# A change to a kernel

A Trainium2 kernel in raw Bass. Each change is traced through the code before it is run; then its result is given, and at the end why.

## The inputs

From the reference program:

~~~python
D_MODEL = 1024
BATCH = 1
SEQ = 512
DEPTH = 2
HEAD_DIM = 128
RET_HEADS = D_MODEL // (2 * HEAD_DIM)
RET_DK = HEAD_DIM
RET_DV = HEAD_DIM
HGRN_HEADS = D_MODEL // (2 * HEAD_DIM)
HGRN_DK = HEAD_DIM
HGRN_DV = HEAD_DIM
RET_WIDTH = RET_HEADS * RET_DV
HGRN_WIDTH = HGRN_HEADS * HGRN_DV
MIX_WIDTH = RET_WIDTH + HGRN_WIDTH
RET_QK_W = RET_HEADS * RET_DK
HGRN_QK_W = HGRN_HEADS * HGRN_DK
SPLIT_SIZES = (RET_QK_W, RET_QK_W, RET_WIDTH, RET_WIDTH,
               HGRN_QK_W, HGRN_QK_W, HGRN_WIDTH, HGRN_WIDTH)
IN_COLS = sum(SPLIT_SIZES)
D_FF = 2816
CONV_WIDTH = 3
CHUNK = 64
ROPE_BASE = 10000.0
EPS = 1e-6
N_MOD = 6
PLE_DIM = 256
HEAD_DIM_2 = 64
N_Q_HEADS = 16
N_KV_HEADS = 4
Q_PER_KV = N_Q_HEADS // N_KV_HEADS
WINDOW = 128
BLOCK = 128
ROPE_THETA = 10000.0
ATT_Q = N_Q_HEADS * HEAD_DIM_2
ATT_KV = N_KV_HEADS * HEAD_DIM_2
RW_HEADS = 16
RW_HEAD = 64
RW_DIM = RW_HEADS * RW_HEAD
DECAY_RANK = 64
ICLR_RANK = 64
GATE_RANK = 160
FFN_DIM = 2816
CONV_W = 3
def setup_inputs(seed=0):
    out = dict(first_inputs(seed))
    for name, value in second_inputs(seed + 1).items():
        if name != "x":
            out[name + "_2"] = value
    return out
def setup_inputs(seed=0):
    import zlib
    import numpy as np
    out = dict(_drawn_inputs(seed))
    spreads = {}
    factors = {'ret_norm_w': 6.259,
     'hgrn_norm_w': 5.295,
     'hgrn_lb_logits': 8.0,
     'norm2_w': 2.92,
     'conv_b': 8.0,
     'att_sinks_2': 4.739,
     'rw_gn_b_2': 4.947,
     'conv_b_2': 4.929}
    for name, (base, spread) in spreads.items():
        noise = np.random.default_rng([zlib.crc32(name.encode()), seed]).standard_normal(out[name].shape)
        drawn = base * np.exp(spread * noise) if base else spread * noise
        out[name] = __import__('jax').numpy.asarray(drawn.astype(out[name].dtype))
    for name, factor in factors.items():
        out[name] = (out[name] * factor).astype(out[name].dtype)
    return out
~~~

## The kernel

This version passes the check below. Parts that the changes do not touch are left out, as marked.

~~~python
from contextlib import ExitStack
import numpy as np
import concourse.bass as bass
from concourse import mybir
F32 = mybir.dt.float32
F32R = mybir.dt.float32r
I32 = mybir.dt.int32
ALU = mybir.AluOpType
ACT = mybir.ActivationFunctionType
AX = mybir.AxisListType
P = 128
D = 1024
S = 512
KD = D // P
DEPTH = 2
EPS = 1e-6
# ... lines 17 to 23 stand in the diff
        self.free = [sem(f"{name}_free{r}") for r in range(readers)]
        self.depth = depth
        self.claimed = self.made = 0
        self.got = [0] * readers
# ... lines 28 to 37 left out
    def get(self, eng, r=0):
# ... lines 39 to 44 left out
class Steps:
    def __init__(self, eng, own):
        self.eng, self.own, self.count, self.last = eng, own, 0, None
    def do(self, ins, signal=None):
        if signal is None:
            self.count += 1
            signal = (self.own, self.count)
        ins.then_inc(signal[0], 1)
        self.last = signal
        return signal
    def settle(self):
        if self.last is not None:
            self.eng.wait_ge(*self.last)
class Scope:
    def __init__(self, nc, ctx, tag):
        self.nc, self.ctx, self.tag, self.sems = nc, ctx, tag, []
    def sb(self, name, shape, dt=F32):
        return self.ctx.enter_context(self.nc.sbuf_tensor(f"{self.tag}_{name}", shape, dt))
    def ps(self, name, shape):
        return self.ctx.enter_context(self.nc.psum_tensor(f"{self.tag}_{name}", shape, F32))
    def sem(self, name):
        s = self.ctx.enter_context(self.nc.semaphore(f"{self.tag}_{name}"))
        self.sems.append(s)
        return s
    def flow(self, name, depth, readers=1):
        return Flow(self.sem, name, depth, readers)
    def clear(self):
        nc = self.nc
        engines = (nc.gpsimd, nc.vector, nc.scalar, nc.tensor, nc.sync)
        for i, s in enumerate(self.sems):
# ... lines 75 to 115 stand in the diff
        for k in range(ks):
# ... lines 117 to 119 left out
            pe.matmul(out, self.hi[:, s, a], hh[:, k0 + k, :], start=first and k == 0, stop=False)
            pe.matmul(out, self.hi[:, s, a], hl[:, k0 + k, :], start=False, stop=False)
            mm = pe.matmul(out, self.lo[:, s, a], hh[:, k0 + k, :], start=False, stop=last and k == ks - 1)
            if k == ks - 1:
                mm.then_inc(self.used, 1)
            yield k
    def project(self, pe, out, hh, hl, k0=0, first=True, last=True, between=None, ready=None):
        for k in self.blocks(pe, out, hh, hl, k0, first, last, ready):
            if between is not None:
                between(k)
    def project_tokens(self, pe, outs, hh, hl, u, cols, ready=None):
# ... lines 131 to 141 left out
        mm.then_inc(self.used, 1)
class Norm:
    def __init__(self, sc, h_hi, h_lo, sq, xn, h, acc, rstd):
        self.sq, self.xn, self.h, self.acc, self.rstd = sq, xn, h, acc, rstd
        self.hh, self.hl = h_hi, h_lo
        self.f_sq = sc.flow("norm_sq", 2)
        self.f_sum = sc.flow("norm_sum", 1)
        self.f_acc = sc.flow("norm_acc", 1)
        self.f_rstd = sc.flow("norm_rstd", 1)
        self.f_xn = sc.flow("norm_xn", 2)
        self.f_h = sc.flow("norm_h", 2)
        self.f_hi = sc.flow("norm_hi", KD)
        self.f_lo = sc.flow("norm_lo", KD)
# ... lines 155 to 165 left out
    def act_affine(self, st, scale, shift):
        for k in range(KD):
# ... lines 168 to 170 left out
            st.do(st.eng.activation(self.h[:, b, :], self.xn[:, b, :], ACT.Identity,
                                    scale=scale[:, k:k + 1], bias=bias), self.f_h.put())
# ... lines 173 to 184 left out
    def dve_normalise(self, st, x):
        self.f_rstd.get(st.eng)
        for k in range(KD + 1):
# ... lines 188 to 192 left out
            if k >= 1:
# ... lines 194 to 201 stand in the diff
                                       ALU.subtract), (self.f_h.free[0], k + 1))
# ... lines 203 to 208 left out
class Ada:
    def __init__(self, sc, bank, c_act, ones, units, slots=2):
        self.SLOTS = slots
        self.units, self.bank, self.c_act, self.ones = units, bank, c_act, ones
        self.raw = sc.sb("ada_raw", [P, self.SLOTS, D])
        self.rows = sc.sb("ada_rows", [P, 2, P])
        self.loaded = [sc.sem(f"ada_loaded{i}") for i in range(self.SLOTS)]
        self.scaled, self.summed, self.used = sc.sem("ada_scaled"), sc.sem("ada_summed"), sc.sem("ada_used")
        self.at = 0
    def load(self, sp, n):
        if n >= self.SLOTS:
            sp.wait_ge(self.summed, n - self.SLOTS + 1)
        sp.dma_start(self.raw[:, n % self.SLOTS, :], self.units[n]).then_inc(self.loaded[n % self.SLOTS], 16)
    def scale(self, st, n):
        s = n % self.SLOTS
        st.eng.wait_ge(self.loaded[s], 16 * (n // self.SLOTS + 1))
        w = self.raw[:, s, :].rearrange("p (k m) -> p k m", k=KD)
        c = self.c_act[:, :].unsqueeze(2).broadcast_to([P, KD, P])
        st.do(st.eng.tensor_tensor(w, w, c, ALU.mult), (self.scaled, n + 1))
    def add(self, st, n):
        st.eng.wait_ge(self.scaled, n + 1)
        if n >= 2:
            st.eng.wait_ge(self.used, n - 1)
        w = self.raw[:, n % self.SLOTS, :].rearrange("p (k m) -> p m k", k=KD)
        st.do(st.eng.tensor_reduce(self.rows[:, n % 2, :], w, AX.X, ALU.add), (self.summed, n + 1))
    def product(self, pe):
# ... lines 235 to 238 left out
        mm.then_inc(self.used, 1)
A_COLS = {"norm1": 8, "norm2": 8, "ret_w": 4, "hgrn_w": 4, "lb0": 4, "lb1": 4, "lsel": 1, "ada_b": 32, "ada_b_next": 16,
          "conv0": KF, "conv1": KF, "conv2": KF, "conv_b": KF}
RW = 1024
# ... lines 243 to 245 left out
def offsets(cols):
    at, out = 0, {}
# ... lines 248 to 255 left out
def prologue(nc, io, keep):
    with ExitStack() as ctx:
        sc = Scope(nc, ctx, "pro")
        bank = sc.ps("bank", [P, 512])
        ada = Ada(sc, bank, keep["c_act"], keep["ones"], [io["ada_first"][n] for n in range(16)], slots=8)
# ... lines 261 to 264 left out
        with nc.Block() as block:
# ... lines 266 to 276 left out
            def _(act):
                act.wait_ge(in_, 64)
                act.activation(e[:, :], keep["c_raw"][:, :], ACT.Exp, scale=-1.0).then_inc(sig, 1)
            @block.vector
            def _(dve):
# ... lines 282 to 291 left out
                for n in range(16):
                    ada.add(st, n)
                dve.wait_ge(ada.used, 16)
                st.do(dve.tensor_tensor(keep["mod_pre"][:, :], bank[:, 0:16], par[:, :], ALU.add))
            @block.gpsimd
            def _(pool):
                st = Steps(pool, pool_own)
                pool.wait_ge(c_made, 1)
                for n in range(16):
                    ada.scale(st, n)
            @block.tensor
            def _(pe):
                for _ in range(16):
                    ada.product(pe)
# ... lines 306 to 312 stand in the diff
        hh, hl = sc.sb("h_hi", [P, KD, S], F32R), sc.sb("h_lo", [P, KD, S], F32R)
        mh, ml = sc.sb("m_hi", [P, KD, S], F32R), sc.sb("m_lo", [P, KD, S], F32R)
        units = [(io["a_wv"][l, g, u], D) for g in range(2) for u in range(4)]
# ... lines 316 to 322 stand in the diff
        masks = sc.sb("masks", [P, LEVELS, P], I32)
        reset = sc.sb("reset", [P, S])
        scale1 = sc.sb("scale1", [P, KD])
        raw, sw = sc.sb("raw", [P, 2, S]), sc.sb("sw", [P, 2, S])
# ... lines 327 to 347 left out
        par_in, const_in = sc.sem("par_in"), sc.sem("const_in")
        par_made = sc.sem("par_made")
# ... lines 350 to 365 left out
        own_a, own_v, own_p = sc.sem("act_own"), sc.sem("dve_own"), sc.sem("pool_own")
        def ada_at(k):
            return k * 3 // 4
# ... lines 369 to 372 left out
        with nc.Block() as block:
            @block.sync
# ... lines 375 to 381 stand in the diff
                        sp.dma_start(decay[:, :, :], io["a_decay"]).then_inc(const_in, 16)
                        sp.dma_start(masks[:, :, :], io["a_masks"]).then_inc(const_in, 16)
                        sp.dma_start(reset[:, :], io["a_reset"]).then_inc(const_in, 16)
                    for k in range(32):
                        if 8 + ada_at(k) + 2 == n:
                            ada.load(sp, k)
            @block.gpsimd
# ... lines 389 to 398 stand in the diff
                st = Steps(act, own_a)
                def silu_parts(i, dst):
                    st.settle()
                    st.do(act.activation(dst, banks[i % 2][:, :], ACT.Copy))
# ... lines 403 to 405 left out
                    st.do(act.activation(sg[:, :], banks[i % 2][:, :], ACT.Tanh, scale=0.5), (p_free, i + 1))
                    st.settle()
                    st.do(act.activation(sg[:, :], sg[:, :], ACT.Identity, scale=0.5, bias=keep["eps"][:, 3:4]),
# ... lines 409 to 451 left out
                act.wait_ge(par_made, 1)
# ... lines 453 to 455 left out
                for n in range(8):
                    ws.high(st, n + 1)
                    if n % 4 == 3:
                        act.wait_ge(ws.used, n + 1)
# ... lines 460 to 463 left out
                for G in range(9):
                    J = G - 1
                    for u in range(3):
# ... lines 467 to 488 left out
                        act.wait_ge(ws.used, 8 + i + 1)
# ... lines 490 to 493 left out
                        elif G < 4:
# ... lines 495 to 499 left out
                            act.dma_start(sw[0:64, u, :], raw[64:128, u, :]).then_inc(sw_in[u], 16)
                            act.dma_start(sw[64:128, u, :], raw[0:64, u, :]).then_inc(sw_in[u], 16)
                        elif u == 0:
# ... lines 503 to 507 left out
                            if h == 0:
                                act.wait_ge(par_made, 2)
# ... lines 510 to 520 left out
            def _(pe):
# ... lines 522 to 545 left out
                def values(h):
                    at = [0, 512, 896, 1152]
# ... lines 548 to 665 left out
            def mask_scores(st, h):
# ... lines 667 to 669 left out
                at = [0, 512, 896, 1152]
                for j in range(4):
# ... lines 672 to 674 left out
                    src = banks[2 + j][:, 0:n] if j < 3 else banks[4][:, 256:384]
# ... lines 676 to 741 left out
            def keep_level(st, h, li):
# ... lines 743 to 745 left out
                src = banks[2 + f % 2][:, :].rearrange("p (c i) -> p c i", c=4)
# ... lines 747 to 771 left out
            def _(dve):
                st = Steps(dve, own_v)
                norm.dve_sums(st)
                dve.wait_ge(par_in, 16)
# ... lines 776 to 783 left out
                dve.wait_ge(const_in, 80)
# ... lines 785 to 836 left out
                dve.wait_ge(ada.used, 32)
                st.settle()
                st.do(dve.tensor_tensor(keep["mod"][:, :], banks[7][:, 0:32], cols("ada_b"), ALU.add))
                for n in range(KD):
                    dve.wait_ge(ws.used, first_out + n + 1)
# ... lines 842 to 844 left out
                                                   op0=ALU.mult, op1=ALU.add), (y_free, n + 1))
# ... lines 846 to 852 stand in the diff
        hh, hl = sc.sb("h_hi", [P, KD, S], F32R), sc.sb("h_lo", [P, KD, S], F32R)
# ... lines 854 to 860 stand in the diff
        scale2 = sc.sb("scale2", [P, KD])
        norm = Norm(sc, hh, hl, conv, y, sc.sb("nh", [P, 2, S]), sc.sb("nacc", [P, S]), sc.sb("nrstd", [P, S]))
        par_in, par_made = sc.sem("par_in"), sc.sem("par_made")
        a_made, conv_made, silu_made, y_made, v_free = (sc.sem("a_made"), sc.sem("conv_made"), sc.sem("silu_made"),
                                                        sc.sem("y_made"), sc.sem("v_free"))
        lo_made, out_free = sc.sem("y_lo_made"), sc.sem("out_free")
        own_a, own_v, own_p = sc.sem("act_own"), sc.sem("dve_own"), sc.sem("pool_own")
        def col(name, i):
            return par[:, A_AT[name][0] + i:A_AT[name][0] + i + 1]
        with nc.Block() as block:
            @block.sync
# ... lines 872 to 888 stand in the diff
                norm.act_sums(st, x, banks[6], keep["eps"][:, 0:1], ws)
                act.wait_ge(par_made, 1)
                norm.act_affine(st, scale2, keep["mod"][:, KD:2 * KD])
                for j in range(KF + 1):
                    if j < KF:
                        for u in range(2):
                            ws.high(st, 2 * j + u + 1 if 2 * j + u + 1 < 2 * KF else 0)
                        act.wait_ge(ws.used, 2 * j + 1)
# ... lines 897 to 899 left out
                        st.do(act.activation(a_in[:, j % 2, 2:S + 2], banks[j % 2][:, :], ACT.Copy), (a_made, j + 1))
# ... lines 901 to 925 left out
            def _(dve):
                st = Steps(dve, own_v)
                norm.dve_sums(st)
                dve.wait_ge(par_in, 16)
# ... lines 930 to 937 left out
                for j in range(KF + 1):
# ... lines 939 to 951 left out
                    if j >= 1:
                        i = j - 1
                        dve.wait_ge(silu_made, j)
                        dve.wait_ge(ws.used, 2 * j)
# ... lines 956 to 963 left out
                dve.wait_ge(ada.used, 16)
# ... lines 965 to 967 left out
                for n in range(KD):
                    dve.wait_ge(ws.used, 2 * KF + 3 * (n + 1))
# ... lines 970 to 982 left out
C = 64
NC = S // C
INV_LEVELS = (2, 4, 8, 16, 32)
def rope_tables(nc, io, keep):
    with ExitStack() as ctx:
        sc = Scope(nc, ctx, "rt")
# ... lines 989 to 993 left out
        hi = np.float32(6.28125)
        mid = np.float32(np.round((two_pi - float(hi)) * 2.0 ** 20) / 2.0 ** 20)
        low = np.float32(two_pi - float(hi) - float(mid))
# ... lines 997 to 1031 left out
def sigmoid_steps(st, dst, src, signal, half, bias=0.0, free=None):
    act = st.eng
    st.settle()
    st.do(act.activation(dst, src, ACT.Tanh, scale=0.5, bias=bias), free)
    st.settle()
    st.do(act.activation(dst, dst, ACT.Identity, scale=0.5, bias=half), signal)
def b_columns(par):
    def col(name, i):
        return par[:, B_AT[name][0] + i:B_AT[name][0] + i + 1]
# ... lines 1041 to 1047 stand in the diff
        par = sc.sb("par", [P, B_N])
        oh, ol = sc.sb("o_hi", [P, KD, S], F32R), sc.sb("o_lo", [P, KD, S], F32R)
# ... lines 1050 to 1056 stand in the diff
        s = sc.sb("s", [P, 3, 1024])
# ... lines 1058 to 1060 left out
        mx, nmx, es, den = (sc.sb("mx", [P, 3, 4]), sc.sb("nmx", [P, 3, 4]), sc.sb("es", [P, 3, 4]),
                            sc.sb("den", [P, 3, 4]))
        acc, rstd = sc.sb("acc", [P, S]), sc.sb("rstd", [P, S])
        norm = Norm(sc, hh, hl, raw, sw, rot, acc, rstd)
        par_in, const_in, par_made = sc.sem("par_in"), sc.sem("const_in"), sc.sem("par_made")
# ... lines 1066 to 1071 left out
        own_a, own_v, own_p = sc.sem("own_a"), sc.sem("own_v"), sc.sem("own_p")
        slot_unit = [4 + 2 + t // 2 for t in range(20)]
        T = 16
        with nc.Block() as block:
            @block.sync
# ... lines 1077 to 1083 stand in the diff
            @block.gpsimd
# ... lines 1085 to 1092 stand in the diff
                def exps(t):
# ... lines 1094 to 1101 left out
                def keep_transposed(t):
# ... lines 1103 to 1105 left out
                    for i in range(2):
                        st.settle()
                        st.do(act.activation(pt[:, t % 3, 512 * i:512 * (i + 1)], banks[4 + i][:, :], ACT.Copy),
# ... lines 1109 to 1120 left out
                act.wait_ge(par_in, 16)
                norm.act_affine(st, par[:, B_AT["norm_mix_pre"][0]:B_AT["norm_mix_pre"][1]], None)
                nr = 0
                for n in range(20):
# ... lines 1125 to 1128 left out
                    act.wait_ge(ws.used, n + 1)
# ... lines 1130 to 1217 left out
            def _(dve):
# ... lines 1219 to 1263 left out
                dve.wait_ge(const_in, 32)
# ... lines 1265 to 1284 left out
                for m in range(8):
                    dve.wait_ge(ws.used, 20 + m + 1)
                    dve.wait_ge(ga_made, m + 1)
                    st.settle()
                    st.do(dve.tensor_tensor(mixed[:, m, :], mixed[:, m, :], banks[2 + m % 2][:, :], ALU.mult),
                          (y_free, m + 1))
# ... lines 1291 to 1304 stand in the diff
        e0, e1, kn, yq = sc.sb("e0", [P, S]), sc.sb("e1", [P, S]), sc.sb("kn", [P, S]), sc.sb("yq", [P, S])
        gg, bonus = sc.sb("gg", [P, 2, S]), sc.sb("bonus", [P, 2, S])
        wa, gd = sc.sb("wa", [P, S]), sc.sb("gd", [P, 2, S])
        lr, g2 = sc.sb("lr", [P, 2, P]), sc.sb("g2", [P, 2, 2, P])
        halves = sc.sb("halves", [P, 16])
        at_, rt = sc.sb("at", [P, 2, S]), sc.sb("rt", [P, 2, S])
# ... lines 1311 to 1313 left out
        ec = sc.sb("ec", [P, 2, NC])
# ... lines 1315 to 1321 stand in the diff
        wa_made, gd_made, lr_made, g_made = sc.sem("wa_made"), sc.sem("gd_made"), sc.sem("lr_made"), sc.sem("g_made")
# ... lines 1323 to 1335 left out
        own_a, own_v, own_p = sc.sem("own_a"), sc.sem("own_v"), sc.sem("own_p")
# ... lines 1337 to 1349 left out
        def read(name, p):
            e = place[name, p]
            return readers[order[e]], order[:e + 1].count(order[e])
# ... lines 1353 to 1359 left out
        with nc.Block() as block:
            @block.sync
# ... lines 1362 to 1368 stand in the diff
                        sp.dma_start(reset[:, :], io["b_reset"]).then_inc(const_in, 16)
                    if n >= 2 and (n - 2) % 3 == 0 and (n - 2) // 3 < PAIRS:
# ... lines 1371 to 1383 stand in the diff
                    e = place[name, p]
                    if e >= 2:
                        who = order[e - 2]
                        pe.wait_ge(readers[who], order[:e - 1].count(who))
# ... lines 1388 to 1424 left out
                for n in range(3):
                    ws.project(pe, claim("low", n), hh, hl)
                ws.project(pe, claim("k", 0), hh, hl)
                for p in range(PAIRS + 1):
                    steps = iter(range(24))
                    def chain_on(count=1):
                        if p:
                            for _ in range(count):
                                chain(p - 1, next(steps))
                    if p == PAIRS:
                        chain_on(24)
# ... lines 1436 to 1442 stand in the diff
                        chain_on()
                        ws.project(pe, claim("r", p), hh, hl, between=lambda k: chain_on(1 + (k == 3)))
# ... lines 1445 to 1447 left out
                        ws.project(pe, claim("v", p), hh, hl, between=lambda k: chain_on(1 + (k in (2, 5))))
# ... lines 1449 to 1451 left out
                        pe.matmul(out, g2[:, p % 2, 0, :], gd[:, 0, :], start=True, stop=False)
                        chain_on()
                        pe.matmul(out, g2[:, p % 2, 1, :], gd[:, 1, :], start=False, stop=True).then_inc(g_made, 1)
# ... lines 1455 to 1507 left out
            def _(act):
                st = Steps(act, own_a)
                def copy_out(name, p, f, n):
                    act.wait_ge(ws.used, n + 1)
# ... lines 1512 to 1528 left out
                act.wait_ge(par_made, 1)
# ... lines 1530 to 1538 left out
                for p in range(PAIRS + 1):
# ... lines 1540 to 1589 left out
                    if p < PAIRS:
                        for j, dst in enumerate((vt, bt, ktt)):
                            act.wait_ge(tr_made, 3 * p + j + 1)
                            for i in range(4):
                                g, h = i // 2, i % 2
                                src = banks[4 - 2 * (j % 2) + g][0:C, :].rearrange("p (c h k) -> p c h k", c=4, h=2)[:, :, h, :]
# ... lines 1596 to 1608 left out
            def _(dve):
                st = Steps(dve, own_v)
                def do(ins, signal=None):
                    st.do(ins, signal)
                    st.settle()
# ... lines 1614 to 1632 left out
                dve.wait_ge(par_in, 16)
# ... lines 1634 to 1641 left out
                dve.wait_ge(const_in, 48)
# ... lines 1643 to 1743 left out
class PostNorm:
    def __init__(self, sc, y, sq, acc, rstd):
        self.y, self.sq, self.acc, self.rstd = y, sq, acc, rstd
        self.sq_made, self.sq_used = sc.sem("pn_sq_made"), sc.sem("pn_sq_used")
        self.sum_made, self.rstd_made = sc.sem("pn_sum_made"), sc.sem("pn_rstd_made")
# ... lines 1749 to 1771 left out
    def pe(self, pe, bank, ones):
        pe.wait_ge(self.sq_used, KD)
# ... lines 1774 to 1780 stand in the diff
        par = sc.sb("par", [P, B_N])
        units = []
# ... lines 1783 to 1789 stand in the diff
        acc, rstd = sc.sb("acc", [P, S]), sc.sb("rstd", [P, S])
        pn = PostNorm(sc, y_all, sq, acc, rstd)
        par_in, sig_made, g_free, y_free = sc.sem("par_in"), sc.sem("sig_made"), sc.sem("g_free"), sc.sem("y_free")
# ... lines 1793 to 1795 left out
        own_a, own_v, own_p = sc.sem("own_a"), sc.sem("own_v"), sc.sem("own_p")
        with nc.Block() as block:
# ... lines 1798 to 1810 stand in the diff
                ws.high(st, 0)
                for m in range(KD):
                    ws.high(st, 2 * m + 1)
                    act.wait_ge(ws.used, 2 * m + 1)
# ... lines 1815 to 1842 left out
            def _(dve):
# ... lines 1844 to 1850 left out
                for m in range(KD):
                    dve.wait_ge(sig_made, m + 1)
                    dve.wait_ge(ws.used, 2 * m + 2)
# ... lines 1854 to 1857 left out
                    st.do(dve.tensor_tensor(mixed[:, m, :], mixed[:, m, :], sig[:, m % 2, :], ALU.add), (m_made, m + 1))
                    st.settle()
                    st.do(dve.tensor_copy(mh[:, m, :], mixed[:, m, :]))
                    st.settle()
                    st.do(dve.tensor_tensor(ml[:, m, :], mixed[:, m, :], mh[:, m, :].bitcast(F32), ALU.subtract),
                          (ml_made, m + 1))
                dve.wait_ge(par_in, 16)
                for m in range(KD):
                    dve.wait_ge(ws.used, 16 + m + 1)
                    st.settle()
                    st.do(dve.tensor_copy(y_all[:, m, :], banks[4 + m % 2][:, :]), (z_made, m + 1))
# ... lines 1869 to 1871 left out
                pn.dve_add(st, x, par[:, B_AT["norm_mix_post"][0]:B_AT["norm_mix_post"][1]])
# ... lines 1873 to 1879 stand in the diff
        par = sc.sb("par", [P, B_N])
        col = b_columns(par)
# ... lines 1882 to 1888 stand in the diff
        conv = work[:, 4 * pad:4 * pad + 4 * S].rearrange("p (b s) -> p b s", b=4)
        down = work[:, 0:KD * S].rearrange("p (b s) -> p b s", b=KD)
        y = sc.sb("y", [P, 2, S])
        norm = Norm(sc, hh, hl, conv[:, 0:2, :], conv[:, 2:4, :], a_in[:, 0:2, 0:S], a_in[:, 2, 0:S], a_in[:, 3, 0:S])
        par_in, a_made, conv_made, gelu_made = sc.sem("par_in"), sc.sem("a_made"), sc.sem("conv_made"), sc.sem("gelu_made")
        lo_made, z_made, pads_made = sc.sem("y_lo_made"), sc.sem("z_made"), sc.sem("pads_made")
        own_a, own_v, own_p = sc.sem("own_a"), sc.sem("own_v"), sc.sem("own_p")
        sq, acc, rstd = sc.sb("sq", [P, S]), sc.sb("acc", [P, S]), sc.sb("rstd", [P, S])
        sq_made, acc_made, sum_made, r_made = sc.sem("sq_made"), sc.sem("acc_made"), sc.sem("sum_made"), sc.sem("r_made")
        with nc.Block() as block:
# ... lines 1899 to 1912 stand in the diff
                norm.act_sums(st, x, banks[6], keep["eps"][:, 0:1], ws)
                act.wait_ge(par_in, 16)
                norm.act_affine(st, par[:, B_AT["norm_ffn_pre"][0]:B_AT["norm_ffn_pre"][1]], None)
                for n in range(2 * KF + 2):
                    if n < 2 * KF:
                        if n + 1 < 2 * KF:
                            ws.high(st, n + 1)
                        act.wait_ge(ws.used, n + 1)
# ... lines 1921 to 1925 left out
                        st.do(act.activation(a_in[:, n % 4, 2:S + 2], banks[n % 2][:, :], ACT.Copy), (a_made, n + 1))
# ... lines 1927 to 1961 left out
            def _(dve):
                st = Steps(dve, own_v)
                def do(ins, signal=None):
                    st.do(ins, signal)
                    st.settle()
                norm.dve_sums(st)
                norm.dve_normalise(st, x)
                dve.wait_ge(par_in, 16)
# ... lines 1970 to 1991 left out
                for m in range(KD):
                    dve.wait_ge(ws.used, 2 * KF + 3 * (m + 1))
# ... lines 1994 to 2005 left out
# ... lines 2006 to 2012 stand in the diff
        par = sc.sb("par", [P, B_N])
        xh, xl = sc.sb("x_hi", [P, KD, S], F32R), sc.sb("x_lo", [P, KD, S], F32R)
# ... lines 2015 to 2021 stand in the diff
        par_in, ple_in, pl_made, xl_made = sc.sem("par_in"), sc.sem("ple_in"), sc.sem("pl_made"), sc.sem("xl_made")
        e_made, e_kept, g_free, sig_made, ge_made = (sc.sem("e_made"), sc.sem("e_kept"), sc.sem("g_free"),
                                                     sc.sem("sig_made"), sc.sem("ge_made"))
        own_a, own_v, own_p = sc.sem("own_a"), sc.sem("own_v"), sc.sem("own_p")
        def e_done(m):
            return (ws.used, m // 4 + 1) if m % 4 == 3 else (e_made, m - m // 4 + 1)
# ... lines 2028 to 2033 left out
        with nc.Block() as block:
            @block.sync
# ... lines 2036 to 2048 stand in the diff
                ws.high(st, 1)
                for m in range(KD):
                    act.wait_ge(*e_done(m))
                    st.settle()
                    st.do(act.activation(ge[:, m, :], banks[m % 2][:, :], ACT.Copy), (e_kept, m + 1))
                    if m == 3:
                        ws.high(st, 2)
                for m in range(KD):
                    ws.high(st, min(3 + m, len(units) - 1))
                    act.wait_ge(ws.used, 3 + m)
# ... lines 2059 to 2087 left out
            def _(dve):
                st = Steps(dve, own_v)
                def do(ins, signal=None):
                    st.do(ins, signal)
                    st.settle()
                dve.wait_ge(ple_in, 16)
                do(dve.tensor_copy(ph[:, :, :], ple[:, :, :]), (pl_made, 1))
                do(dve.tensor_tensor(plo[:, :, :], ple[:, :, :], ph[:, :, :].bitcast(F32), ALU.subtract), (pl_made, 2))
                for k in range(KD):
                    do(dve.tensor_copy(xh[:, k, :], x[:, k, :]))
                    do(dve.tensor_tensor(xl[:, k, :], x[:, k, :], xh[:, k, :].bitcast(F32), ALU.subtract), (xl_made, k + 1))
                dve.wait_ge(par_in, 16)
# ... lines 2100 to 2105 left out
                pn.dve_add(st, x, par[:, B_AT["norm_ple"][0]:B_AT["norm_ple"][1]])
# ... lines 2107 to 2117 stand in the diff
    ple_b(nc, io, keep, l)
def final_norm_a(nc, io, keep):
    with ExitStack() as ctx:
        sc = Scope(nc, ctx, "fn")
# ... lines 2122 to 2163 left out
def store(nc, io, keep):
    with ExitStack() as ctx:
        sc = Scope(nc, ctx, "st")
# ... lines 2167 to 2173 left out
def program(nc, io):
    with ExitStack() as ctx:
        sc = Scope(nc, ctx, "keep")
# ... lines 2177 to 2191 stand in the diff
    *b, k, n = w.shape
# ... lines 2193 to 2196 left out
def token_units(w, cols):
    *b, k, n = w.shape
    v = w.reshape(*b, k * cols // (D * P), D // cols, P, cols)
    return np.ascontiguousarray(np.swapaxes(v, -3, -2)).reshape(*b, k * cols // (D * P), P, D)
# ... lines 2201 to 2222 left out
def arrays_a(inp):
# ... lines 2224 to 2230 left out
    ada = tiles(inp["ada_w"])
# ... lines 2232 to 2255 left out
    io = {n[3:]: nc.dram_tensor(n, a.shape, mybir.dt.from_np(a.dtype), kind="ExternalInput").ap()
          for n, a in arrays.items()}
# ... lines 2258 to 2284 left out
def arrays_b(inp):
# ... lines 2286 to 2290 left out
    at = att_q + 2 * att_kv
    rw = w[:, :, at:at + 3 * RW + 288]
    rkv = [tiles(rw[:, :, i * RW:(i + 1) * RW]) for i in (1, 0, 2)]
    low = np.concatenate([rw[:, :, 3 * RW:], np.zeros((DEPTH, D, 96), np.float32)], -1)
    mu = g["rw_mu"]
    g2 = np.concatenate([g["rw_g2"], np.zeros((DEPTH, 96, RW), np.float32)], 1)
# ... lines 2297 to 2331 left out
~~~

## The check

Each version is built for the chip and then run in the instruction-level simulator with its race detector on. The run must end, and the outputs must be finite and agree with the reference within bounds. A version can fail by a data race, a semaphore race, a deadlock, NaN or inf, wrong values, a read of memory that it has not written, or a refusal by the build. The simulator fills memory that was never written with NaN and refuses most reads of bytes that still belong to an earlier tile.

## Change 1, to the kernel above

~~~diff
--- before.py
+++ after.py
@@ -17,7 +17,7 @@
 GN_EPS = 64e-5
 FF = 2816
 KF = FF // P
-SPLIT = 2
+SPLIT = 4
 class Flow:
     def __init__(self, sem, name, depth, readers=1):
         self.full = sem(f"{name}_full")
@@ -75,41 +75,49 @@
             engines[i % 5].sem_clear(s)
         self.nc.all_engine_barrier()
 class Weights:
-    def __init__(self, sc, units, raw=4):
-        self.units, self.ring = units, raw
-        self.raw = sc.sb("w_raw", [P, raw, D])
+    def __init__(self, sc, units, ring):
+        self.units = units
+        self.hi_in, self.lo_in = ring["hi_in"], ring["lo_in"]
+        self.base = list(ring["count"])
+        for n in range(len(units)):
+            ring["count"][n % SPLIT] += 16
         self.hi = sc.sb("w_hi", [P, SPLIT, D], F32R)
         self.lo = sc.sb("w_lo", [P, SPLIT, D], F32R)
-        self.loaded = [sc.sem(f"w_loaded{i}") for i in range(raw)]
-        self.hi_made = sc.sem("w_hi_made")
-        self.lo_made = sc.sem("w_lo_made")
+        self.neg_made = sc.sem("w_neg_made")
         self.used = sc.sem("w_used")
         self.hi_at = 0
         self.taken = 0
-    def load(self, sp, n):
+    def landed(self, n):
+        return self.base[n % SPLIT] + 16 * (n // SPLIT + 1)
+    def load_high(self, pool, n):
         src, width = self.units[n]
-        if n >= self.ring:
-            sp.wait_ge(self.lo_made, n - self.ring + 1)
-        sp.dma_start(self.raw[:, n % self.ring, 0:width], src).then_inc(self.loaded[n % self.ring], 16)
+        if n >= SPLIT:
+            pool.wait_ge(self.used, n - SPLIT + 1)
+        pool.dma_start(self.hi[:, n % SPLIT, 0:width], src).then_inc(self.hi_in[n % SPLIT], 16)
+    def add_raw(self, pool, n):
+        src, width = self.units[n]
+        pool.wait_ge(self.neg_made, n + 1)
+        pool.dma_start(self.lo[:, n % SPLIT, 0:width], src, accum_op=ALU.add).then_inc(self.lo_in[n % SPLIT], 16)
+    def begin(self, pool):
+        for n in range(SPLIT):
+            self.load_high(pool, n)
+        self.add_raw(pool, 0)
+        self.add_raw(pool, 1)
+    def feed(self, pool, n):
+        self.add_raw(pool, n - 2)
+        if n < len(self.units):
+            self.load_high(pool, n)
     def high(self, st, upto):
-        while self.hi_at <= min(upto, len(self.units) - 1):
+        while self.hi_at <= min(upto + 1, len(self.units) - 1):
             n, width = self.hi_at, self.units[self.hi_at][1]
             self.hi_at += 1
-            st.eng.wait_ge(self.loaded[n % self.ring], 16 * (n // self.ring + 1))
-            if n >= SPLIT:
-                st.eng.wait_ge(self.used, n - SPLIT + 1)
-            st.do(st.eng.activation(self.hi[:, n % SPLIT, 0:width], self.raw[:, n % self.ring, 0:width], ACT.Copy),
-                  (self.hi_made, n + 1))
-    def low(self, st, n):
-        width = self.units[n][1]
-        st.eng.wait_ge(self.hi_made, n + 1)
-        st.do(st.eng.tensor_tensor(self.lo[:, n % SPLIT, 0:width], self.raw[:, n % self.ring, 0:width],
-                                   self.hi[:, n % SPLIT, 0:width].bitcast(F32), ALU.subtract),
-              (self.lo_made, n + 1))
+            st.eng.wait_ge(self.hi_in[n % SPLIT], self.landed(n))
+            st.do(st.eng.activation(self.lo[:, n % SPLIT, 0:width], self.hi[:, n % SPLIT, 0:width].bitcast(F32),
+                                    ACT.Copy, scale=-1.0), (self.neg_made, n + 1))
     def take(self, pe):
         n = self.taken
         self.taken += 1
-        pe.wait_ge(self.lo_made, n + 1)
+        pe.wait_ge(self.lo_in[n % SPLIT], self.landed(n))
         return n % SPLIT
     def blocks(self, pe, out, hh, hl, k0=0, first=True, last=True, ready=None):
         s, ks = self.take(pe), self.units[self.taken - 1][1] // P
@@ -194,8 +202,7 @@
                 b = self.f_h.get(st.eng)
                 st.do(st.eng.tensor_copy(self.hh[:, k - 1, :], self.h[:, b, :]), self.f_hi.put())
     def pool(self, st, ws):
-        ws.low(st, 0)
-        ws.low(st, 1)
+        ws.begin(st.eng)
         for k in range(KD):
             st.eng.wait_ge(self.f_hi.full, k + 1)
             st.do(st.eng.tensor_tensor(self.hl[:, k, :], self.h[:, k % 2, :], self.hh[:, k, :].bitcast(F32),
@@ -306,7 +313,7 @@
         sc.clear()
 def mixer_a(nc, io, keep, l):
     with ExitStack() as ctx:
-        sc = Scope(nc, ctx, "ma")
+        sc = Scope(nc, ctx, f"ma{l}")
         x = keep["x"]
         banks = [sc.ps(f"bank{i}", [P, 512]) for i in range(8)]
         par = sc.sb("par", [P, A_N])
@@ -316,7 +323,7 @@
         units += [(io["a_wh"][l, g, n], D) for g in range(2) for n in range(12)]
         units += [(io["a_wo"][l, n], D) for n in range(KD)]
         first_out = 8 + 24
-        ws = Weights(sc, units)
+        ws = Weights(sc, units, keep["ring"])
         ada = Ada(sc, banks[7], keep["c_act"], keep["ones"], [io["ada"][l, n] for n in range(32)])
         cos, sin = sc.sb("cos", [P, S]), sc.sb("sin", [P, S])
         decay = sc.sb("decay", [P, HEADS, S])
@@ -375,7 +382,6 @@
             def _(sp):
                 sp.dma_start(par[:, :], io["a_par"][l]).then_inc(par_in, 16)
                 for n in range(len(units)):
-                    ws.load(sp, n)
                     if n == 3:
                         sp.dma_start(cos[:, :], io["a_cos"]).then_inc(const_in, 16)
                         sp.dma_start(sin[:, :], io["a_sin"]).then_inc(const_in, 16)
@@ -389,10 +395,10 @@
             def _(pool):
                 st = Steps(pool, own_p)
                 norm.pool(st, ws)
-                for n in range(2, len(units)):
-                    ws.low(st, n)
+                for n in range(4, len(units) + 2):
+                    ws.feed(pool, n)
                     for k in range(32):
-                        if 8 + ada_at(k) == n:
+                        if 8 + ada_at(k) == n - 2:
                             ada.scale(st, k)
             @block.scalar
             def _(act):
@@ -846,7 +852,7 @@
         sc.clear()
 def ffn_a(nc, io, keep, l):
     with ExitStack() as ctx:
-        sc = Scope(nc, ctx, "fa")
+        sc = Scope(nc, ctx, f"fa{l}")
         x = keep["x"]
         banks = [sc.ps(f"bank{i}", [P, 512]) for i in range(8)]
         par = sc.sb("par", [P, A_N])
@@ -854,7 +860,7 @@
         yh, yl = sc.sb("y_hi", [P, KF, S], F32R), sc.sb("y_lo", [P, KF, S], F32R)
         units = [(io["a_wgv"][l, n], D) for n in range(2 * KF)]
         units += down_units(io["a_wd"], l)
-        ws = Weights(sc, units)
+        ws = Weights(sc, units, keep["ring"])
         ada = Ada(sc, banks[7], keep["c_act"], keep["ones"], [io["ada"][l, 32 + n] for n in range(16)], slots=1)
         a_in = sc.sb("a_in", [P, 2, S + 2])
         conv, y = sc.sb("conv", [P, 2, S]), sc.sb("y", [P, 2, S])
@@ -872,17 +878,16 @@
             def _(sp):
                 sp.dma_start(par[:, :], io["a_par"][l]).then_inc(par_in, 16)
                 for n in range(len(units)):
-                    ws.load(sp, n)
                     if n >= 4 and n % 2 == 0 and (n - 4) // 2 < 16:
                         ada.load(sp, (n - 4) // 2)
             @block.gpsimd
             def _(pool):
                 st = Steps(pool, own_p)
                 norm.pool(st, ws)
-                for n in range(2, len(units)):
-                    ws.low(st, n)
-                    if n >= 3 and n % 2 == 1 and (n - 3) // 2 < 16:
-                        ada.scale(st, (n - 3) // 2)
+                for n in range(4, len(units) + 2):
+                    ws.feed(pool, n)
+                    if n >= 5 and n % 2 == 1 and (n - 5) // 2 < 16:
+                        ada.scale(st, (n - 5) // 2)
             @block.scalar
             def _(act):
                 st = Steps(act, own_a)
@@ -1041,7 +1046,7 @@
     return col
 def attention_b(nc, io, keep, l, hh, hl, mixed):
     with ExitStack() as ctx:
-        sc = Scope(nc, ctx, "at")
+        sc = Scope(nc, ctx, f"at{l}")
         x = keep["x"]
         half = keep["eps"][:, 3:4]
         banks = [sc.ps(f"bank{i}", [P, 512]) for i in range(8)]
@@ -1050,7 +1055,7 @@
         units = [(io["b_wk"][l, n], D) for n in range(2)] + [(io["b_wv"][l, n], D) for n in range(2)]
         units += [(io["b_wq"][l, n], D) for n in range(8)] + [(io["b_wga"][l, n], D) for n in range(8)]
         units += [(io["b_woa"][l, n], D) for n in range(8)]
-        ws = Weights(sc, units)
+        ws = Weights(sc, units, keep["ring"])
         raw, sw, rot = sc.sb("raw", [P, 2, S]), sc.sb("sw", [P, 2, S]), sc.sb("rot", [P, 2, S])
         kpad = sc.sb("kpad", [P, 2, P + S])
         v_tok = sc.sb("v_tok", [P, 4, 256])
@@ -1077,7 +1082,6 @@
             def _(sp):
                 sp.dma_start(par[:, :], io["b_par"][l]).then_inc(par_in, 16)
                 for n in range(len(units)):
-                    ws.load(sp, n)
                     if n == 1:
                         sp.dma_start(band[:, :], io["b_band"]).then_inc(const_in, 16)
                         sp.dma_start(sink[:, :], io["b_sink"][l]).then_inc(const_in, 16)
@@ -1085,8 +1089,8 @@
             def _(pool):
                 st = Steps(pool, own_p)
                 norm.pool(st, ws)
-                for n in range(2, len(units)):
-                    ws.low(st, n)
+                for n in range(4, len(units) + 2):
+                    ws.feed(pool, n)
             @block.scalar
             def _(act):
                 st = Steps(act, own_a)
@@ -1291,14 +1295,14 @@
         sc.clear()
 def rwkv_b(nc, io, keep, l, hh, hl, y_all):
     with ExitStack() as ctx:
-        sc = Scope(nc, ctx, "rw")
+        sc = Scope(nc, ctx, f"rw{l}")
         half = keep["eps"][:, 3:4]
         banks = [sc.ps(f"bank{i}", [P, 512]) for i in range(8)]
         par = sc.sb("par", [P, B_N])
         col = b_columns(par)
         units = [(io["b_wlow"][l, n], D) for n in range(3)]
         units += [(io["b_wrkv"][l, n], D) for n in range(3 * PAIRS)]
-        ws = Weights(sc, units, raw=3)
+        ws = Weights(sc, units, keep["ring"])
         z = sc.sb("z", [P, 2, S + 1])
         r, ks, v, kp = sc.sb("r", [P, S]), sc.sb("ks", [P, S]), sc.sb("v", [P, S]), sc.sb("kp", [P, S])
         lw, a, kt, cum = sc.sb("lw", [P, S]), sc.sb("a", [P, S]), sc.sb("kt", [P, S]), sc.sb("cum", [P, S])
@@ -1315,7 +1319,7 @@
         rhs, uu, state = sc.sb("rhs", [P, C]), sc.sb("uu", [P, C]), sc.sb("state", [P, C])
         lm = sc.sb("lm", [P, 10, C])
         bones, reset = sc.sb("bones", [P, P]), sc.sb("reset", [P, S])
-        par_in, const_in, low_in, par_made = sc.sem("par_in"), sc.sem("const_in"), sc.sem("low_in"), sc.sem("par_made")
+        par_in, const_in, low_in, par_made = sc.sem("par_in"), sc.sem("const_in"), [sc.sem("low_in0"), sc.sem("low_in1")], sc.sem("par_made")
         p_free, pd_free = sc.sem("p_free"), sc.sem("pd_free")
         pn_free = sc.sem("pn_free")
         z_free = sc.sem("z_free")
@@ -1362,7 +1366,6 @@
             def _(sp):
                 sp.dma_start(par[:, :], io["b_par"][l]).then_inc(par_in, 16)
                 for n in range(len(units)):
-                    ws.load(sp, n)
                     if n == 1:
                         sp.dma_start(lm[:, :, :], io["b_lm"]).then_inc(const_in, 16)
                         sp.dma_start(bones[:, :], io["b_bones"]).then_inc(const_in, 16)
@@ -1371,13 +1374,13 @@
                         p = (n - 2) // 3
                         if p >= 2:
                             sp.wait_ge(g_made, p - 1)
-                        sp.dma_start(lr[:, p % 2, :], io["b_wlr"][l, p]).then_inc(low_in, 16)
-                        sp.dma_start(g2[:, p % 2, :, :], io["b_wg2"][l, p]).then_inc(low_in, 16)
+                        sp.dma_start(lr[:, p % 2, :], io["b_wlr"][l, p]).then_inc(low_in[p % 2], 16)
+                        sp.dma_start(g2[:, p % 2, :, :], io["b_wg2"][l, p]).then_inc(low_in[p % 2], 16)
             @block.gpsimd
             def _(pool):
-                st = Steps(pool, own_p)
-                for n in range(len(units)):
-                    ws.low(st, n)
+                ws.begin(pool)
+                for n in range(4, len(units) + 2):
+                    ws.feed(pool, n)
             @block.tensor
             def _(pe):
                 def claim(name, p):
@@ -1436,7 +1439,7 @@
                     else:
                         if p == 0:
                             pe.wait_ge(wa_made, 1)
-                        pe.wait_ge(low_in, 32 * (p + 1))
+                        pe.wait_ge(low_in[p % 2], 32 * (p // 2 + 1))
                         whole("w", p, lr[0:64, p % 2, :], wa[0:64, :], lr_made)
                         chain_on()
                         whole("a", p, lr[64:128, p % 2, :], wa[64:128, :], lr_made)
@@ -1774,7 +1777,7 @@
         pe.matmul(bank[:, :], ones[:, :], self.acc[:, :], start=True, stop=True).then_inc(self.sum_made, 1)
 def mix_b(nc, io, keep, l, hh, hl, mixed, y_all):
     with ExitStack() as ctx:
-        sc = Scope(nc, ctx, "mx")
+        sc = Scope(nc, ctx, f"mx{l}")
         x = keep["x"]
         half = keep["eps"][:, 3:4]
         banks = [sc.ps(f"bank{i}", [P, 512]) for i in range(8)]
@@ -1783,7 +1786,7 @@
         for n in range(KD):
             units += [(io["b_wgb"][l, n], D), (io["b_wor"][l, n], D)]
         units += [(io["b_wout"][l, n], D) for n in range(KD)]
-        ws = Weights(sc, units)
+        ws = Weights(sc, units, keep["ring"])
         yh, yl = sc.sb("y_hi", [P, KD, S], F32R), sc.sb("y_lo", [P, KD, S], F32R)
         mh, ml = sc.sb("m_hi", [P, KD, S], F32R), sc.sb("m_lo", [P, KD, S], F32R)
         sig, sq = sc.sb("sig", [P, 2, S]), sc.sb("sq", [P, 2, S])
@@ -1798,13 +1801,11 @@
             @block.sync
             def _(sp):
                 sp.dma_start(par[:, :], io["b_par"][l]).then_inc(par_in, 16)
-                for n in range(len(units)):
-                    ws.load(sp, n)
             @block.gpsimd
             def _(pool):
-                st = Steps(pool, own_p)
-                for n in range(len(units)):
-                    ws.low(st, n)
+                ws.begin(pool)
+                for n in range(4, len(units) + 2):
+                    ws.feed(pool, n)
             @block.scalar
             def _(act):
                 st = Steps(act, own_a)
@@ -1873,7 +1874,7 @@
         sc.clear()
 def ffn_b(nc, io, keep, l):
     with ExitStack() as ctx:
-        sc = Scope(nc, ctx, "fb")
+        sc = Scope(nc, ctx, f"fb{l}")
         x = keep["x"]
         half = keep["eps"][:, 3:4]
         banks = [sc.ps(f"bank{i}", [P, 512]) for i in range(8)]
@@ -1882,7 +1883,7 @@
         hh, hl = sc.sb("h_hi", [P, KD, S], F32R), sc.sb("h_lo", [P, KD, S], F32R)
         yh, yl = sc.sb("y_hi", [P, KF, S], F32R), sc.sb("y_lo", [P, KF, S], F32R)
         units = [(io["b_wup"][l, n], D) for n in range(2 * KF)] + down_units(io["b_wd"], l)
-        ws = Weights(sc, units, raw=3)
+        ws = Weights(sc, units, keep["ring"])
         pad = S + 2
         work = sc.sb("work", [P, 4 * pad + 4 * S])
         a_in = work[:, 0:4 * pad].rearrange("p (b s) -> p b s", b=4)
@@ -1899,14 +1900,12 @@
             @block.sync
             def _(sp):
                 sp.dma_start(par[:, :], io["b_par"][l]).then_inc(par_in, 16)
-                for n in range(len(units)):
-                    ws.load(sp, n)
             @block.gpsimd
             def _(pool):
                 st = Steps(pool, own_p)
                 norm.pool(st, ws)
-                for n in range(2, len(units)):
-                    ws.low(st, n)
+                for n in range(4, len(units) + 2):
+                    ws.feed(pool, n)
             @block.scalar
             def _(act):
                 st = Steps(act, own_a)
@@ -2006,7 +2005,7 @@
         sc.clear()
 def ple_b(nc, io, keep, l):
     with ExitStack() as ctx:
-        sc = Scope(nc, ctx, "pl")
+        sc = Scope(nc, ctx, f"pl{l}")
         x = keep["x"]
         half = keep["eps"][:, 3:4]
         banks = [sc.ps(f"bank{i}", [P, 512]) for i in range(8)]
@@ -2015,7 +2014,7 @@
         ple = sc.sb("ple", [P, 2, S])
         ph, plo = sc.sb("p_hi", [P, 2, S], F32R), sc.sb("p_lo", [P, 2, S], F32R)
         units = [(io["b_wple"][l, n], D) for n in range(2)] + [(io["b_wpg"][l, n], D) for n in range(KD)]
-        ws = Weights(sc, units)
+        ws = Weights(sc, units, keep["ring"])
         ge, sig, sq = sc.sb("ge", [P, KD, S]), sc.sb("sig", [P, 2, S]), sc.sb("sq", [P, 2, S])
         acc, rstd = sc.sb("acc", [P, S]), sc.sb("rstd", [P, S])
         pn = PostNorm(sc, ge, sq, acc, rstd)
@@ -2036,13 +2035,11 @@
             def _(sp):
                 sp.dma_start(ple[:, :, :], io["b_p"][l]).then_inc(ple_in, 16)
                 sp.dma_start(par[:, :], io["b_par"][l]).then_inc(par_in, 16)
-                for n in range(len(units)):
-                    ws.load(sp, n)
             @block.gpsimd
             def _(pool):
-                st = Steps(pool, own_p)
-                for n in range(len(units)):
-                    ws.low(st, n)
+                ws.begin(pool)
+                for n in range(4, len(units) + 2):
+                    ws.feed(pool, n)
             @block.scalar
             def _(act):
                 st = Steps(act, own_a)
@@ -2107,11 +2104,11 @@
         sc.clear()
 def layer_b(nc, io, keep, l):
     with ExitStack() as ctx:
-        hh = ctx.enter_context(nc.sbuf_tensor("bh_hi", [P, KD, S], F32R))
-        hl = ctx.enter_context(nc.sbuf_tensor("bh_lo", [P, KD, S], F32R))
-        mixed = ctx.enter_context(nc.sbuf_tensor("mixed", [P, KD, S], F32))
+        hh = ctx.enter_context(nc.sbuf_tensor(f"bh{l}_hi", [P, KD, S], F32R))
+        hl = ctx.enter_context(nc.sbuf_tensor(f"bh{l}_lo", [P, KD, S], F32R))
+        mixed = ctx.enter_context(nc.sbuf_tensor(f"mixed{l}", [P, KD, S], F32))
         attention_b(nc, io, keep, l, hh, hl, mixed)
-        y_all = ctx.enter_context(nc.sbuf_tensor("y_all", [P, KD, S], F32))
+        y_all = ctx.enter_context(nc.sbuf_tensor(f"y_all{l}", [P, KD, S], F32))
         rwkv_b(nc, io, keep, l, hh, hl, y_all)
         mix_b(nc, io, keep, l, hh, hl, mixed, y_all)
     ffn_b(nc, io, keep, l)
@@ -2177,15 +2174,18 @@
         keep = {"x": sc.sb("x", [P, KD, S]), "c_raw": sc.sb("c_raw", [P, KD]), "c_act": sc.sb("c_act", [P, KD]),
                 "mod_pre": sc.sb("mod_pre", [P, 16]), "mod": sc.sb("mod", [P, 32]), "ones": sc.sb("ones", [P, P]),
                 "eye": sc.sb("eye", [P, P]), "eps": sc.sb("eps", [P, 4])}
+        keep["ring"] = {"hi_in": [ctx.enter_context(nc.semaphore(f"w_hi_in{i}")) for i in range(SPLIT)],
+                        "lo_in": [ctx.enter_context(nc.semaphore(f"w_lo_in{i}")) for i in range(SPLIT)],
+                        "count": [0] * SPLIT}
         prologue(nc, io, keep)
-        with nc.Fori(0, DEPTH) as l:
+        for l in range(DEPTH):
             mixer_a(nc, io, keep, l)
             ffn_a(nc, io, keep, l)
         final_norm_a(nc, io, keep)
         if "b_pos" in io:
             keep["b_cos"], keep["b_sin"] = sc.sb("b_cos", [P, S]), sc.sb("b_sin", [P, S])
             rope_tables(nc, io, keep)
-            with nc.Fori(0, DEPTH) as l:
+            for l in range(DEPTH):
                 layer_b(nc, io, keep, l)
         store(nc, io, keep)
 def tiles(w):
~~~

### Trace

1. The diff, in order.
   - `SPLIT` goes from 2 to 4.
   - `Weights` loses `raw`, `loaded`, `hi_made` and `lo_made`. It gains `hi_in`/`lo_in` (four persistent semaphores each), `base`, `neg_made`, `landed`, `load_high`, `add_raw`, `begin` and `feed`. `high` now writes minus hi into `lo`, and `take` waits on `lo_in`.
   - `Norm.pool` calls `begin`.
   - Scope tags and layer tensors carry `l`.
   - sync no longer loads weights. The pool bodies run `feed(n)` for n = 4..len+1, with `ada.scale` moved to match.
   - rwkv's `low_in` becomes two semaphores.
   - `keep["ring"]` is created, and both `Fori` loops become Python loops.

2. Protocol for one unit, first trips. `begin` loads hi 0..3 with no wait, then `add_raw(0)` waits `neg_made >= 1` and `add_raw(1)` waits 2. `feed(4)` runs `add_raw(2)` (neg 3), then load 4 after `used >= 1`. In a 40-unit mixer the last feed is n=41: `add_raw(39)`, with no load because of the guard. Every unit gets exactly one load and one add.

3. Can load n overwrite hi while PE still reads it? Unit n shares its slot with n-4. `pool.wait_ge(self.used, n - SPLIT + 1)` is n-3, the increment of unit n-4's last matmul. The Trainium skill (TensorE page) has matmuls complete in program order, so all reads of n-4 have ended.

4. Does the activation overwrite `lo` too early? It waits `hi_in` at `landed(n)`, and that DMA was issued only after `used >= n-3`. The activation is thus ordered behind PE's last read of lo n-4. The accumulate is issued after `neg_made >= n+1`. PE waits only on `lo_in`, but the chain hi_in → activation → neg_made → add → lo_in covers its read of hi as well.

5. Semaphore counting. Could two DMAs in flight share `hi_in[s]`? Load n+4 needs `used >= n+1`, which needs `lo_in` of n, which needs load n finished. The same chain separates adds n and n+4. Each wait meets only a full 16.
   - Bases: rwkv has 27 units, if PAIRS is 8, adding 112, 112, 112, 96 to slots 0..3. The next scope copies `ring["count"]` per slot before adding, so the uneven counts are kept.
   - The persistent eight are outside `self.sems`, so `clear` leaves them alone. With a runtime loop a fixed base would fail, but `for l in range(DEPTH)` emits each layer with its own base.

6. Does ACT deadlock at the start? `Norm.pool` begins with adds 0 and 1 and needs neg 2, just as the old code needed hi 0 and 1. In mix_b `ws.high(st, 0)` now does 0 and 1. With `SPLIT` 2 the old code could not reach hi 2 before `used` was 1, so ahead of the norm the largest useful `upto` was 1. The new form reaches unit 2, already loaded by `begin`. ACT does not need `feed(4)` before the affine that pool's norm work depends on.

7. Middle trip, ffn_a, j=10. ACT calls high(21) and high(22), making units 22 and 23. Load 23 sits in `feed(23)`, needs `used >= 20` and follows `add_raw(21)`, which needs neg 22: made. Before it, pool ran `ada.scale(8)` at n=21. That scale needs the single ada slot free, so DVE's add 7. The old high(22) waited `used >= 21`, which needed low(20), which followed the same scale 8. The dependency on DVE is unchanged.

8. ada.scale itself: old scale m followed low(2m+3), whose hi needed `used >= 2m+2`. New scale m is at n=2m+5, after load 2m+5 with `used >= 2m+2`. In the mixer, unit u gives u-1 both ways. In its first loop, `ws.high(st, n + 1)` needs load n+2, behind scales of units up to n-1. The following wait for unit n required those same scales. The add placements on DVE are left out, but no dependency is stronger at the next ACT wait.

9. Last trips. ffn_a j=21: high(43) reaches unit 44, then high(0) does nothing. ple_b: m=7 gives high(9), clamped at 9. m=0 gives high(3), hence unit 4, whose load needs `used >= 1`, reached after unit 0; its preceding `add_raw(2)` has neg 3 from high(1). No cycle.

10. Sync is no longer paced by weights. Does that break `low_in`? Pairs 0 and 1 may now be in flight together, but they use different semaphores. Pair 2 adds to `low_in[0]` only after `g_made >= 1`, which follows PE's wait for 32 and its matmuls reading `lr` and `g2` slot 0. For p=7 PE waits `low_in[1] >= 128`, and pairs 1, 3, 5, 7 give 4·32. The ada loads keep their `summed` waits, and the const groups are awaited in full where printed (80, 48, 32).

11. Legality. `hi` is F32R and the source F32, so the load is a cast. The Trainium skill (DMA page) says a float32r destination always casts, and that cast and accumulate belong to GpSimd; both are issued by `pool`. The add has F32R `lo` holding minus hi, so the intended result is raw minus hi, as the old subtraction gave. Would the source be rounded before the add, leaving zero? The skill does not say. The printed code computes the right quantity if the sum is formed in fp32. ACT's operands are SBUF on both sides, and scale -1 is exact.

12. Warning on accumulating DMAs: nothing else may touch the bytes while one runs. ACT's write is waited for, PE waits for the full 16, and add n+4 is behind `used`. This holds.

13. Space. Scopes with raw=4 go from 16+16 KiB to 32 KiB, no change. ffn_b grows by 4096 bytes: keep with cos/sin 21776, hh/hl 32768, yh/yl 90112, weights 32768, work 16416, y 4096, sq/acc/rstd 6144. That is 204080 plus `par`, against about 212,800. About 8,700 bytes remain for `par`, room for over 2100 columns. `rwkv_b`'s printed tensors come to about 180376 bytes plus `par`, but three allocation lines are left out, so the total cannot be closed.

14. Names: with unrolling, repeated tensor and semaphore names would clash. The tags `ma`, `fa`, `at`, `rw`, `mx`, `fb`, `pl` and the layer tensors all carry `l`. Semaphores per scope change by a handful, and contexts release them.

15. Weighing: the orderings, counts and progress all close. What remains open is rwkv_b's space and the rounding point of the casting accumulate. The riskiest new access is the accumulate into `lo`, closed by `pool.wait_ge(self.neg_made, n + 1)` before it and PE's `lo_in` wait after it. The forecast is a pass.

Verdict before the run: it passes the check (chance of passing: 75 in 100).

### Result

The version passed the check. It also gave the right result on a Trainium2 chip.

## Why change 1 passed

A near version failed with a semaphore race:

~~~text
SemaphoreRace: PE (I-15600) waits for semaphore $182 rw0_low_in >= 32, which can be met by SP (I-15366) (incremented it to 16), SP (I-15367) (incremented it to 32) and also by SP (I-15368) (incremented it to 48), SP (I-15369) (incremented it to 64): on hardware the wait may pass after either.
~~~

From that version to this one:

~~~diff
--- before.py
+++ after.py
@@ -1320,5 +1320,5 @@
         lm = sc.sb("lm", [P, 10, C])
         bones, reset = sc.sb("bones", [P, P]), sc.sb("reset", [P, S])
-        par_in, const_in, low_in, par_made = sc.sem("par_in"), sc.sem("const_in"), sc.sem("low_in"), sc.sem("par_made")
+        par_in, const_in, low_in, par_made = sc.sem("par_in"), sc.sem("const_in"), [sc.sem("low_in0"), sc.sem("low_in1")], sc.sem("par_made")
         p_free, pd_free = sc.sem("p_free"), sc.sem("pd_free")
         pn_free = sc.sem("pn_free")
@@ -1375,6 +1375,6 @@
                         if p >= 2:
                             sp.wait_ge(g_made, p - 1)
-                        sp.dma_start(lr[:, p % 2, :], io["b_wlr"][l, p]).then_inc(low_in, 16)
-                        sp.dma_start(g2[:, p % 2, :, :], io["b_wg2"][l, p]).then_inc(low_in, 16)
+                        sp.dma_start(lr[:, p % 2, :], io["b_wlr"][l, p]).then_inc(low_in[p % 2], 16)
+                        sp.dma_start(g2[:, p % 2, :, :], io["b_wg2"][l, p]).then_inc(low_in[p % 2], 16)
             @block.gpsimd
             def _(pool):
@@ -1440,5 +1440,5 @@
                         if p == 0:
                             pe.wait_ge(wa_made, 1)
-                        pe.wait_ge(low_in, 32 * (p + 1))
+                        pe.wait_ge(low_in[p % 2], 32 * (p // 2 + 1))
                         whole("w", p, lr[0:64, p % 2, :], wa[0:64, :], lr_made)
                         chain_on()
~~~

Taking `ws.load(sp, n)` out of sync's loop removes that loop's waits on `lo_made`. In `rwkv_b`, sync can then issue pair 0's and pair 1's `lr` and `g2` loads with nothing between them, since its only remaining guard is `if p >= 2:`.

The near version kept one `low_in`. Its four SP increments, I-15366 to I-15369, reach 16, 32, 48 and 64, and PE's wait for 32 (I-15600) could be met by either pair. The message states this. The DMA skill page gives the rule: DMAs in flight that share a semaphore mix their partial increments, so use one semaphore per in-flight slot.

Here each pair increments `low_in[p % 2]`, and PE waits for `32 * (p // 2 + 1)`. Pair 2 reuses `low_in[0]` only after `sp.wait_ge(g_made, p - 1)`. That follows PE's wait for 32 and its matmul on slot 0 of `g2`.

The starting kernel had the same shared count. Its weight loads and their waits on sync stood between the pairs: load 5 waits `lo_made >= 3` before pair 1. No printed wait on sync there names pair 0's landing.

The weight ring follows the same rule. Load n waits `used >= n - 3`, and PE waits for the full `landed(n)`, so each slot's semaphore has one DMA in flight.

The trace in hindsight. The forecast was right. Step 10 decided it: it asked what sync's lost pacing does to `low_in`, and closed that with the two semaphores and the `g_made` wait. Steps 3 to 5 close the same risk for the weight ring. Step 8 rested partly on the left-out DVE add placements, and step 13 on left-out `rwkv_b` allocations and the unprinted width of `par`. The pass settles that the space suffices and that no cycle forms. The correct result in the simulator, and separately on the chip, settles step 11's doubt that rounding before the accumulate would spoil the values.

To carry over. When a change removes loads and their waits from a queue, check which remaining DMAs on that queue can now be in flight together on one semaphore, and that each wait can be met only by its own DMAs' full count.
